# A change to a kernel

A Trainium2 kernel in Tile for eight cores. Each change is traced through the code before it is run; then its result is given, and at the end why.

## The inputs

From the reference program:

~~~python
D_MODEL = 2048
BATCH = 1
SEQ = 256
DEPTH = 1
HEAD_DIM = 128
MIX_WIDTH = D_MODEL
NSA_HEADS = MIX_WIDTH // 2 // HEAD_DIM
NSA_KV_GROUPS = 2
NSA_HPG = NSA_HEADS // NSA_KV_GROUPS
MOBA_HEADS = MIX_WIDTH // 2 // HEAD_DIM
CMP_LEN = 32
CMP_STRIDE = 16
CMP_HIDDEN = HEAD_DIM
SEL_LEN = 64
SEL_TOPK = 16
WINDOW = 512
MOBA_BLOCK = 256
MOBA_TOPK = 3
D_FF = 4 * D_MODEL
ROPE_THETA = 10000.0
EPS = 1e-6
NSA_Q_CHUNK = 64
MOBA_Q_CHUNK = 16
NSA_Q_W = NSA_HEADS * HEAD_DIM
NSA_KV_W = NSA_KV_GROUPS * HEAD_DIM
NSA_GATE_W = 3 * NSA_HEADS
MOBA_W = MOBA_HEADS * HEAD_DIM
IN_WIDTHS = (NSA_Q_W,) + (NSA_KV_W,) * 6 + (NSA_GATE_W, MOBA_W, MOBA_W, MOBA_W)
IN_COLS = sum(IN_WIDTHS)
kernel_name = 'hymba_nsa_moba_sandwich_adaln_block'
_drawn_inputs = setup_float32
def setup_float32(seed: int = 0) -> dict:
    key = jax.random.key(0)
    ks = jax.random.split(key, 18)
    nrm = lambda k, shape, s: jax.random.normal(k, shape, jnp.float32) * s
    L = DEPTH
    return {
        'x': nrm(ks[0], (BATCH, SEQ, D_MODEL), 1.0),
        'c': nrm(ks[1], (BATCH, D_MODEL), 1.0),
        'w_ada': nrm(ks[2], (L, D_MODEL, 6 * D_MODEL), 0.5 * D_MODEL ** -0.5),
        'b_ada': nrm(ks[3], (L, 6 * D_MODEL), 0.01),
        'pre_norm_mix': 1.0 + nrm(ks[4], (L, D_MODEL), 0.05),
        'post_norm_mix': 1.0 + nrm(ks[5], (L, D_MODEL), 0.05),
        'w_in': nrm(ks[6], (L, D_MODEL, IN_COLS), D_MODEL ** -0.5),
        'cmp_k_pos': nrm(ks[7], (L, CMP_LEN, HEAD_DIM), 0.1),
        'cmp_k_w1': nrm(ks[8], (L, CMP_LEN * HEAD_DIM, CMP_HIDDEN), (CMP_LEN * HEAD_DIM) ** -0.5),
        'cmp_k_w2': nrm(ks[9], (L, CMP_HIDDEN, HEAD_DIM), CMP_HIDDEN ** -0.5),
        'cmp_v_pos': nrm(ks[10], (L, CMP_LEN, HEAD_DIM), 0.1),
        'cmp_v_w1': nrm(ks[11], (L, CMP_LEN * HEAD_DIM, CMP_HIDDEN), (CMP_LEN * HEAD_DIM) ** -0.5),
        'cmp_v_w2': nrm(ks[12], (L, CMP_HIDDEN, HEAD_DIM), CMP_HIDDEN ** -0.5),
        'w_o': nrm(ks[13], (L, MIX_WIDTH, D_MODEL), MIX_WIDTH ** -0.5),
        'pre_norm_ffn': 1.0 + nrm(ks[14], (L, D_MODEL), 0.05),
        'post_norm_ffn': 1.0 + nrm(ks[15], (L, D_MODEL), 0.05),
        'w_up': nrm(ks[16], (L, D_MODEL, D_FF), D_MODEL ** -0.5),
        'w_down': nrm(ks[17], (L, D_FF, D_MODEL), D_FF ** -0.5),
    }
def setup_float32(seed=0):
    import zlib
    import numpy as np
    out = dict(_drawn_inputs(seed))
    spreads = {}
    factors = {'b_ada': 3.394,
     'pre_norm_mix': 4.004,
     'post_norm_mix': 3.463,
     'cmp_k_pos': 8.0,
     'cmp_v_pos': 9.184,
     'pre_norm_ffn': 3.57,
     'post_norm_ffn': 3.918}
    for name, (base, spread) in spreads.items():
        noise = np.random.default_rng([zlib.crc32(name.encode()), seed]).standard_normal(out[name].shape)
        drawn = base * np.exp(spread * noise) if base else spread * noise
        out[name] = __import__('jax').numpy.asarray(drawn.astype(out[name].dtype))
    for name, factor in factors.items():
        out[name] = (out[name] * factor).astype(out[name].dtype)
    return out
def setup_inputs():
    return {k: jnp.asarray(v).astype(jnp.bfloat16) for k, v in setup_float32(0).items()}
~~~

## The kernel

This version passes the check below.

~~~python
import math
import ml_dtypes
import numpy as np
import concourse.bass as bass
from concourse import mybir
from concourse.libnrt import (
    TRN2_NUM_CORES_PER_NODE as NODE,
    PhysicalAddress,
    get_dma_mask_from_physical,
    logical_to_physical_core_id,
)
from concourse.kernels.custom_comms.operand import DstId, remote_transfer
BF = mybir.dt.bfloat16
F32 = mybir.dt.float32
AF = mybir.ActivationFunctionType
ALU = mybir.AluOpType
AX = mybir.AxisListType
ENG = mybir.EngineType
D = 2048
T = 256
DH = 128
EPS = 1e-6
NEG = -1e30
INV_RT_D = 1.0 / math.sqrt(D)
KV0, QM0, VM0 = 1024, 2584, 4632
def input_shard_spec():
    ax = ("core_a", "core_b", "hbm")
    return {"w_up": (None, None, ax), "w_down": (None, ax, None)}
def _routes(logical, node4, dsts, per):
    src = logical_to_physical_core_id(logical, node4, trn_type="TRN2")
    base = logical - logical % 8
    cand = [(d, logical_to_physical_core_id(base + d, node4, trn_type="TRN2")) for d in dsts]
    taken, out = 0, []
    for d, dst in sorted(cand, key=lambda c: get_dma_mask_from_physical(src, c[1]).bit_count()):
        free = get_dma_mask_from_physical(src, dst) & ~taken
        mine = [e for e in range(16) if free >> e & 1][:per]
        assert len(mine) == per
        mask = sum(1 << e for e in mine)
        taken |= mask
        pa = PhysicalAddress.from_phys(dst)
        out.append((d, DstId(rid=pa.rid, pnc=pa.pnc), mask))
    return out
def _tables():
    pos = np.arange(T, dtype=np.float32)
    inv = (10000.0 ** (-np.arange(0, DH, 2, dtype=np.float32) / DH)).astype(np.float32)
    ang = inv[:, None] * pos[None, :]
    cos = np.concatenate([np.cos(ang), np.cos(ang)], 0)
    sin = np.concatenate([-np.sin(ang), np.sin(ang)], 0)
    sc = DH ** -0.5
    rope = np.concatenate([cos, sin], 1).astype(np.float32)
    role = np.zeros((8, 128, 6), np.float32)
    role[0::2] = [1, 0, sc, 0, 0, 1]
    role[1::2] = [0, 1, 1, 0, sc, 0]
    role[6, :, 0:2] = [0, 1]
    p = np.arange(128)
    ident = np.eye(128)
    mask = np.where(p[None, :] <= p[:, None], 0.0, NEG)
    cm = np.zeros((128, 2, 16))
    for qt in range(2):
        for i in range(16):
            cm[:, qt, i] = np.where((16 * i + 31 <= qt * 128 + p) & (i < 15), 0.0, NEG)
    tok = p[:, None] % 16 == np.arange(16)[None, :]
    cb = np.concatenate([ident, mask, cm.reshape(128, 32), tok], 1).astype(ml_dtypes.bfloat16)
    bones = (p[:, None] // 8 == p[None, :] // 8).astype(np.float32)
    return rope, role, cb, bones
def kernel(tc, ins, outs):
    nc = tc.nc
    out = outs[0]
    rope_d, role_d, cb_d, bones_d = (
        nc.inline_tensor(a, name=n) for n, a in zip(["rope_tab", "role_tab", "cb_tab", "bones_tab"], _tables()))
    G = [list(range(8))]
    dep = mybir.DependencyInfo(mybir.DependencyClass.Sync, mybir.DependencyReason.DATA)
    chain = []
    window = [3]
    held = []
    def load(dst, src, small=False):
        h = nc.sync.dma_start(out=dst, in_=src)
        if small:
            return h
        if len(chain) >= window[0]:
            tc.add_manual_dep(h.ins, chain[-window[0]].ins.name, dep, reason="load window")
        while held:
            tc.add_manual_dep(h.ins, held.pop().ins.name, dep, reason="an exchange goes first")
        chain.append(h)
        return h
    with (
        tc.sbuf_pool(name="w", bufs=1) as wp,
        tc.sbuf_pool(name="a", bufs=1) as ap,
        tc.sbuf_pool(name="tmp", bufs=2) as tp,
        tc.sbuf_pool(name="w8", bufs=12) as w8,
        tc.psum_pool(name="pm", bufs=3) as pm,
        tc.psum_pool(name="pss", bufs=3) as ps_s,
        tc.psum_pool(name="pst", bufs=2) as ps_t,
    ):
        modall = ap.tile([128, 8, 4], F32, name="modall")
        modall2 = ap.tile([128, 8, 2], F32, name="modall2")
        modall4 = ap.tile([128, 8, 4], F32, name="modall4")
        modall3 = ap.tile([128, 8, 2], F32, name="modall3")
        kvr = ap.tile([128, 7, 272], BF, name="kvr")
        qkr = ap.tile([128, 4, 256], BF, name="qkr")
        call = ap.tile([128, 8, 32], F32, name="call")
        orx = [[ap.tile([128, 1024], BF, name=f"orx{h}{q}") for q in range(2)] for h in range(2)]
        hrx = [ap.tile([128, 8, 16, 16], BF, name=f"hrx{h}") for h in range(2)]
        drx = [[ap.tile([128, n], BF, name=f"drx{h}{q}") for q, n in enumerate(w_)]
               for h, w_ in enumerate([[1024, 1024], [1024, 512, 512]])]
        frx = [ap.tile([128, 8, 256], BF, name=f"frx{h}") for h in range(2)]
        shared = [modall, modall2, modall3, modall4, kvr, qkr, call, *orx[0], *orx[1], *hrx, *drx[0], *drx[1], *frx]
        nc.scalar.preload_act_table_set("natural_log_exp_and_others")
        for h in range(2):
            nc.gpsimd.memset(frx[h][:], 0.0)
        pid = nc.sync.partition_id()
        par = pid & 1
        pair = (pid >> 1) & 3
        quad = pid & 3
        def vload(dst, n, key):
            nc.sync.dma_start(out=dst[16 * n:16 * n + 16, :], in_=ins[key][0].rearrange("(k f) -> k f", k=16))
        vec1 = wp.tile([36, 128], BF, name="vec1")
        vec2 = wp.tile([56, 128], BF, name="vec2")
        x = w8.tile([128, 2, D], BF, name="w8")
        load(x[:, 0], ins["x"][0, 0:128, :])
        vload(vec1, 0, "c")
        vload(vec1, 1, "pre_norm_mix")
        def bload(dst, row, j):
            nc.sync.dma_start(out=dst[row:row + 2, :],
                              in_=ins["b_ada"][0, bass.ds(pid * 256 + 2048 * j, 256)].rearrange("(i f) -> i f", i=2))
        for j in range(2):
            bload(vec1, 32 + 2 * j, j)
        cb = wp.tile([128, 304], BF, name="cb")
        nc.sync.dma_start(out=cb[:], in_=cb_d[:, :])
        load(x[:, 1], ins["x"][0, 128:256, :])
        ident = cb[:, 0:128]
        cmask = cb[:, 128:256]
        kmask = cb[:, 256:288].rearrange("p (q i) -> p q i", q=2)
        sel = wp.tile([128, 8, 128], BF, name="sel")
        nc.gpsimd.memset(sel[:], 0.0)
        for c in range(8):
            nc.gpsimd.tensor_copy(sel[:, c].rearrange("p (t e) -> p t e", e=8)[:, :, c], cb[:, 288:304])
        wada = {}
        def load_ada(j, cuts=(0, 8, 16)):
            if cuts[0] == 0:
                wada[j] = w8.tile([128, 16, 256], BF, name="w8")
            v = ins["w_ada"][0, :, bass.ds(pid * 256 + 2048 * j, 256)].rearrange("(k p) c -> p k c", p=128)
            for a_, b_ in zip(cuts, cuts[1:]):
                load(wada[j][:, a_:b_], v[:, a_:b_])
        load_ada(0)
        load_ada(1, (0, 8, 13, 16))
        wc = {}
        offs = [pid * 256 + KV0, par * 1024 + pair * 256 + QM0, ((pid + 1) & 1) * VM0 + pair * 256]
        def load_in(s, q):
            if q == 0:
                wc[s] = w8.tile([128, 16, 256], BF, name="w8")
            v = ins["w_in"][0, :, bass.ds(offs[s], 256)].rearrange("(k p) c -> p k c", p=128)
            load(wc[s][:, 8 * q:8 * q + 8], v[:, 8 * q:8 * q + 8])
        xsT = [w8.tile([128, 8, T], F32, name="w8") for _ in range(2)]
        hT = w8.tile([128, 16, T], BF, name="w8")
        load_in(0, 0)
        wu, wd = [], []
        wuv = ins["w_up"][0].rearrange("(k p) c -> p k c", p=128)
        wdv = ins["w_down"][0].rearrange("(k p) c -> p k c", p=128)
        def load_up(n):
            m, q = divmod(n, 2)
            if q == 0:
                wu.append(w8.tile([128, 16, 256], BF, name="w8"))
            load(wu[m][:, 8 * q:8 * q + 8], wuv[:, 8 * q:8 * q + 8, 256 * m:256 * m + 256])
        def load_down():
            n = len(wd)
            w = w8.tile([128, 8, 512], BF, name="w8")
            wd.append(w)
            for q in range(2):
                load(w[:, 4 * q:4 * q + 4], wdv[:, 4 * q:4 * q + 4, 512 * n:512 * n + 512])
        with (
            tc.collective(replica_groups=G, shared_outs=[t[:] for t in shared], sems=26) as cc,
            tc.manual_schedule(engines={ENG.PE, ENG.SP}),
        ):
            sems = iter(cc.sems)
            eps = ap.tile([128, 1], F32, name="eps")
            one = ap.tile([1, 1], BF, name="one")
            ones = ap.tile([128, 128], F32, name="ones")
            csrc = ap.tile([128, 2, 16], F32, name="csrc")
            with tc.manual_schedule(engines={ENG.DVE}):
                nc.vector.memset(eps[:], EPS)
                vpid = nc.vector.partition_id()
                vq = vpid & 3
                vg = ((vpid >> 2) & 1) * 4
                nc.vector.memset(one[:], 1.0)
                nc.vector.memset(ones[:], 1.0)
                nc.vector.memset(csrc[:], 0.0)
            def inv_sqrt(dst, src):
                lg = tp.tile([128, 1], F32, name="lg")
                nc.scalar.activation(lg[:], src, AF.Ln, bias=eps[:])
                nc.scalar.activation(dst, lg[:], AF.Exp, scale=-0.5)
            def gather(dst, src):
                sem = next(sems)
                inc = cc.remote_dma_broadcast_einops(dst, src, remote_sem=sem, repeat="R p f -> S p R f")
                cc.wait_inc(sem, inc, acquire=[dst])
            def alltoall(dst, src):
                sem = next(sems)
                inc = cc.remote_dma_broadcast_einops(dst, src, remote_sem=sem, rearrange="R (S t) f -> S (R t) f",
                                                     sizes={"t": 16})
                cc.wait_inc(sem, inc, acquire=[dst])
            ss = ap.tile([128, 2], F32, name="ss")
            rstd = ap.tile([128, 2], F32, name="rstd")
            diag = ap.tile([128, 2, 128], F32, name="diag")
            rstdB = ap.tile([128, 2, 128], F32, name="rstdB")
            for q in range(2):
                sqx = tp.tile([128, D], BF, name="osrc")
                nc.scalar.activation(sqx[:], x[:, q], AF.Square, scale=INV_RT_D, accum_out=ss[:, q:q + 1])
                inv_sqrt(rstd[:, q:q + 1], ss[:, q:q + 1])
                nc.vector.tensor_scalar(diag[:, q], ident, rstd[:, q:q + 1], None, op0=ALU.mult)
            pv = ps_t.tile([128, 36], BF, name="pt")
            nc.tensor.transpose(pv[:], vec1[:], ident[0:36, 0:36])
            px = {}
            for q in range(2):
                for g in range(2):
                    px[q, g] = (ps_s.tile([128, 8, 128], BF, name="sc") if q and g else pm.tile([128, 8, 128], BF, name="mm"))
                    for k in range(8):
                        nc.tensor.transpose(px[q, g][:, k], x[:, q, 1024 * g + 128 * k:1024 * g + 128 * k + 128], ident)
            vt = ap.tile([128, 36], F32, name="vt")
            nc.vector.tensor_copy(vt[:], pv[:])
            pre_m = vt[:, 16:32]
            ec = ap.tile([128, 16], F32, name="ec")
            nc.scalar.activation(ec[:], vt[:, 0:16], AF.Exp, scale=-1.0)
            nc.vector.tensor_scalar(ec[:], ec[:], 1.0, None, op0=ALU.add)
            nc.vector.reciprocal(ec[:], ec[:])
            sil = ap.tile([128, 16], BF, name="sil")
            nc.vector.tensor_mul(sil[:], ec[:], vt[:, 0:16])
            for q in range(2):
                pb_ = ps_t.tile([128, 128], F32, name="pt")
                nc.tensor.matmul(pb_[:], lhsT=ones[:], rhs=diag[:, q], start=True, stop=True)
                nc.scalar.copy(rstdB[:, q], pb_[:])
                for g in range(2):
                    nc.vector.tensor_mul(xsT[g][:, :, 128 * q:128 * q + 128], px[q, g][:],
                                         rstdB[:, q].unsqueeze(1).broadcast_to([128, 8, 128]))
            def warm(src, widths):
                scratch = pm.tile([128, 512], F32, name="mm")
                for w_ in widths:
                    nc.tensor.matmul(scratch[:, 0:w_], lhsT=ident, rhs=src[:].rearrange("p a b -> p (a b)")[:, 0:w_],
                                     start=True, stop=True)
            def ada(j, wide=44, ks=range(16)):
                pa = ps_t.tile([128, 2, wide], F32, name="pt")
                for i in range(2):
                    for k in ks:
                        blocks(pa[:, i], j, i, [k], ks[0], ks[-1])
                return pa[:, :, 0]
            def blocks(dst, j, i, ks, first=0, last=15):
                for k in ks:
                    nc.tensor.matmul(dst, lhsT=wada[j][:, k, 128 * i:128 * i + 128],
                                     rhs=sil[:, k:k + 1].broadcast_to([128, dst.shape[1]]),
                                     start=(k == first), stop=(k == last))
            ms1 = ap.tile([128, 4], F32, name="ms1")
            pa0 = ps_t.tile([128, 3, 32], F32, name="pt")
            pa1 = ps_t.tile([128, 32], F32, name="pt")
            for i in range(2):
                blocks(pa0[:, i], 0, i, range(16))
            for ks in [range(8), range(8, 13), range(13, 16)]:
                blocks(pa0[:, 2], 1, 0, ks)
                blocks(pa1[:], 1, 1, ks)
            nc.vector.tensor_add(ms1[:, 3:4], pa1[:, 0:1], vt[:, 35:36])
            held.append(nc.vector.tensor_add(ms1[:, 0:3], pa0[:, :, 0], vt[:, 32:35]))
            gather(modall[:], ms1[:])
            warm(x, [512] * 4)
            load_in(0, 1)
            rope = wp.tile([128, 512], F32, name="rope")
            load(rope[:], rope_d[:, :])
            role = wp.tile([128, 6], F32, name="role")
            load(role[:], role_d[bass.ds(pid, 1), :, :].rearrange("o p c -> p (o c)"), small=True)
            cpos = wp.tile([16, 128], BF, name="cpos")
            for s, n in enumerate("kv"):
                load(cpos[8 * s:8 * s + 8, :], ins[f"cmp_{n}_pos"][0, bass.ds(quad * 8, 8), :], small=True)
            load_in(2, 0)
            load_in(2, 1)
            load_in(1, 0)
            load_in(1, 1)
            am = ap.tile([128, 8, 2], F32, name="am")
            nc.vector.scalar_tensor_tensor(am[:], modall[:, :, 2:4], 1.0, pre_m.rearrange("p (r i) -> p r i", i=2),
                                           op0=ALU.add, op1=ALU.mult)
            for k in range(16):
                a_, b_ = am[:, k // 2, k % 2:k % 2 + 1], modall[:, k // 2, k % 2:k % 2 + 1]
                if k % 3 == 1:
                    nc.scalar.activation(hT[:, k], xsT[k // 8][:, k % 8], AF.Identity, scale=a_, bias=b_)
                else:
                    nc.vector.tensor_scalar(hT[:, k], xsT[k // 8][:, k % 8], a_, b_, op0=ALU.mult, op1=ALU.add)
            rtab = []
            for s in range(3):
                rt = wp.tile([128, 2, 256], F32, name=f"rtab{s}")
                nc.gpsimd.tensor_scalar(rt[:, 0], rope[:, 0:256], role[:, 2 * s:2 * s + 1], role[:, 2 * s + 1:2 * s + 2],
                                        op0=ALU.mult, op1=ALU.add)
                nc.gpsimd.tensor_scalar(rt[:, 1], rope[:, 256:512], role[:, 2 * s:2 * s + 1], None, op0=ALU.mult)
                rtab.append(rt)
            ys = {}
            def project(s, between=None):
                y = ap.tile([128, 2, 256], BF, name=f"prj{s}")
                ys[s] = y
                pcs = [pm.tile([128, 256], F32, name="mm") for _ in range(2)]
                steps = [(i, k) for i in range(2) for k in range(16)]
                if s == 0:
                    steps.sort(key=lambda step: step[1])
                for n, (i, k) in enumerate(steps):
                    nc.tensor.matmul(pcs[i][:], lhsT=wc[s][:, k, 128 * i:128 * i + 128], rhs=hT[:, k],
                                     start=(k == 0), stop=(k == 15))
                    if k < 15:
                        continue
                    pc = pcs[i]
                    half = tp.tile([128, 256], F32, name="half")
                    nc.scalar.copy(half[0:64], pc[64:128])
                    nc.scalar.copy(half[64:128], pc[0:64])
                    t1 = tp.tile([128, 256], F32, name="t1")
                    nc.vector.tensor_mul(t1[:], pc[:], rtab[s][:, 0])
                    nc.vector.tensor_mul(half[:], half[:], rtab[s][:, 1])
                    done = nc.vector.tensor_add(y[:, i], t1[:], half[:])
                    if between and i == 0:
                        between()
                return done
            sent = []
            def settle(r):
                if sent:
                    slot, counts, src = sent[0]
                    if counts[r]:
                        cc.wait_inc(slot, counts[r], acquire_for_writing=[src], block_collective=True)
            def arms():
                for arm in tc.SwitchCoreId([ENG.Pool], n=4 * NODE):
                    r = arm.logical % 8
                    settle(r)
                    yield arm, r
            def send(s):
                y = ys[s]
                sem, mine = next(sems), next(sems)
                for arm, r in arms():
                    if s == 0:
                        if r < 7:
                            cc.remote_dma_fused([
                                remote_transfer(dst_ids=[did], dma_engine_mask=m, remote_sem=sem.sem,
                                                src=y[:, d // 4 if r < 6 else 0], dst=kvr[:, r, 0:256])
                                for d, did, m in _routes(arm.logical, arm.node_id_4 & 1, list(range(8)), 2)], local_sem=mine)
                    else:
                        slot = (r & 1) + 2 * (s - 1)
                        cc.remote_dma_fused([
                            remote_transfer(dst_ids=[did], dma_engine_mask=m, remote_sem=sem.sem,
                                            src=y[:, d & 1], dst=qkr[:, slot])
                            for d, did, m in _routes(arm.logical, arm.node_id_4 & 1, [r & 6, r | 1], 8)], local_sem=mine)
                sent[:] = [(mine, [16 if s or r < 7 else 0 for r in range(8)], y[:])]
                cc.wait_inc(sem, 14 if s == 0 else 16, acquire=[kvr[:] if s == 0 else qkr[:, 2 * s - 2:2 * s]],
                            expected_ns=2000)
            held.append(project(0))
            send(0)
            cw1 = wp.tile([128, 2, 8, 128], BF, name="cw1")
            cw2 = wp.tile([128, 2, 128], BF, name="cw2")
            for s, n in enumerate("kv"):
                load(cw2[:, s], ins[f"cmp_{n}_w2"][0], small=True)
                load(cw1[:, s], ins[f"cmp_{n}_w1"][0, bass.ds(quad * 1024, 1024), :].rearrange("(l p) c -> p l c", p=128))
            V = [ap.tile([128, 2, 128], BF, name=f"V{b}") for b in range(3)]
            def values(b, srcv):
                pvt = ps_t.tile([128, 2, 128], BF, name="pt")
                for q in range(2):
                    nc.tensor.transpose(pvt[:, q], srcv[:, 128 * q:128 * q + 128], ident)
                nc.scalar.copy(V[b][:], pvt[:])
            qn, qm = qkr[:, 3], qkr[:, 0]
            keys = [kvr[:, 2], kvr[:, 4], qkr[:, 1]]
            kc = ap.tile([128, 16], BF, name="kc")
            vc = ap.tile([16, 128], BF, name="vc")
            nm = [ap.tile([128, 4], F32, name=f"nm{h}") for h in range(2)]
            sm = [ap.tile([128, 4], F32, name=f"sm{h}") for h in range(2)]
            nm3 = ap.tile([128, 2], F32, name="nm3")
            sm3 = ap.tile([128, 2], F32, name="sm3")
            place, P, PT = {}, {}, {}
            for h in range(2):
                for b in range(4):
                    P[h, b] = ap.tile([128, 128 * (h + 1) if b < 3 else 16], BF, name=f"P{h}{b}")
                    PT[h, b] = ap.tile([128, h + 1, 128], BF, name=f"PT{h}{b}")
            def score(h, b, where):
                w = 128 * (h + 1)
                qs = slice(128 * h, 128 * h + 128)
                place[h, b] = where
                if b < 3:
                    nc.tensor.matmul(where, lhsT=(qm if b == 2 else qn)[:, qs], rhs=keys[b][:, 0:w], start=True, stop=False)
                    nc.tensor.matmul(where[:, w - 128:w], lhsT=ident, rhs=cmask, start=False, stop=True)
                else:
                    nc.tensor.matmul(where, lhsT=qn[:, qs], rhs=kc[:], start=True, stop=False)
                    nc.tensor.matmul(where, lhsT=ident, rhs=kmask[:, h], start=False, stop=True)
            def lows(dst, src):
                nc.vector.tensor_reduce(dst, src, AX.X, ALU.max, negate=True)
            def power(h, b):
                if b < 3:
                    n_, s_ = nm[h][:, b:b + 1], sm[h][:, b:b + 1]
                else:
                    n_, s_ = nm3[:, h:h + 1], sm3[:, h:h + 1]
                nc.scalar.activation(P[h, b][:], place[h, b], AF.Exp, bias=n_, accum_out=s_)
            def weigh(h, b):
                p_ = P[h, b][:]
                if b == 2:
                    nc.vector.tensor_scalar(p_, p_, sm[h][:, 2:3], None, op0=ALU.mult)
                elif b == 3:
                    nc.vector.tensor_scalar(p_, p_, sm3[:, h:h + 1], gt[:, h, 0:1], op0=ALU.mult, op1=ALU.mult)
                else:
                    nc.vector.tensor_scalar(p_, p_, sm[h][:, b:b + 1], gt[:, h, b + 1:b + 2], op0=ALU.mult, op1=ALU.mult)
            def flip(h, b):
                pT = ps_t.tile([128, h + 1, 128], BF, name="pt")
                if b == 3:
                    nc.tensor.transpose(pT[0:16, 0], P[h, b][:], ident)
                    nc.vector.tensor_copy(PT[h, b][0:16, 0], pT[0:16, 0])
                    return
                for k in range(h + 1):
                    nc.tensor.transpose(pT[:, k], P[h, b][:, 128 * k:128 * k + 128], ident)
                if b in (0, 2):
                    nc.scalar.copy(PT[h, b][:], pT[:])
                else:
                    nc.vector.tensor_copy(PT[h, b][:], pT[:])
            def mix(h):
                pn = ps_t.tile([128, 2, 128], F32, name="pt")
                for k in range(h + 1):
                    nc.tensor.matmul(pn[:, 1], lhsT=V[2][:, k], rhs=PT[h, 2][:, k], start=(k == 0), stop=(k == h))
                for b in range(2):
                    for k in range(h + 1):
                        nc.tensor.matmul(pn[:, 0], lhsT=V[b][:, k], rhs=PT[h, b][:, k], start=(b == 0 and k == 0), stop=False)
                nc.tensor.matmul(pn[:, 0], lhsT=vc[:], rhs=PT[h, 3][0:16, 0], start=False, stop=True)
                oT = ap.tile([128, 2, 128], BF, name=f"oT{h}")
                nc.scalar.copy(oT[:], pn[:])
                return oT
            waiting = []
            def out_proj(h, oT, osrc, n, later=False, by=None):
                pw = pm.tile([128, 512], F32, name="mm")
                for s in range(2):
                    nc.tensor.matmul(pw[:], lhsT=oT[:, s], rhs=wo[:, s, 512 * n:512 * n + 512],
                                     start=(s == 0), stop=(s == 1))
                def evacuate():
                    if n % 2:
                        done = nc.scalar.copy(osrc[:, 512 * n:512 * n + 512], pw[:])
                        alltoall(orx[h][n // 2][:], osrc[:, 1024 * (n // 2):1024 * (n // 2) + 1024])
                    elif by is not None:
                        done = by.copy(osrc[:, 512 * n:512 * n + 512], pw[:])
                    else:
                        done = nc.vector.tensor_copy(osrc[:, 512 * n:512 * n + 512], pw[:])
                    return done
                if later:
                    waiting.append(evacuate)
                else:
                    return evacuate()
            wo = w8.tile([128, 2, D], BF, name="w8")
            def load_wo(s, q=None):
                cols = slice(0, D) if q is None else slice(1024 * q, 1024 * q + 1024)
                load(wo[:, s, cols], ins["w_o"][0, bass.ds(pid * 128 + 1024 * s, 128), cols])
            ms2 = ap.tile([128, 2], F32, name="ms2")
            ms4 = ap.tile([128, 4], F32, name="ms4")
            vt2 = ap.tile([128, 56], F32, name="vt2")
            post_m, pre_f, post_f = (vt2[:, 16 * n:16 * n + 16].rearrange("p (r i) -> p r i", i=2) for n in range(3))
            def rows(va, vb, name):
                wide = ap.tile([128, 2, 16, 8], BF, name=name + "w")
                for i in range(2):
                    nc.vector.tensor_mul(wide[:, i], va[:, :, i].unsqueeze(1).broadcast_to([128, 16, 8]),
                                         vb[:, :, i].unsqueeze(1).broadcast_to([128, 16, 8]))
                yield
                pr_ = ps_t.tile([128, 2, 128], BF, name="pt")
                for i in range(2):
                    nc.tensor.transpose(pr_[:, i], wide[:, i].rearrange("p t c -> p (t c)"), ident)
                r_ = ap.tile([128, 256], F32, name=name)
                nc.scalar.copy(r_[:], pr_[:].rearrange("p i f -> p (i f)"))
                yield r_
            def fold(parts, pf=None, only=None):
                if pf is None:
                    pf = ps_s.tile([128, 256], F32, name="sc")
                cols = [p_[:, 256 * c:256 * c + 256] for p_ in parts for c in range(p_.shape[1] // 256)]
                for c in only or range(8):
                    nc.tensor.matmul(pf[:], lhsT=sel[:, c], rhs=cols[c], start=(c == 0), stop=(c == 7))
                return pf
            def sumsq(src, name):
                jk = tp.tile([128, 256], F32, name="jk")
                sq = ap.tile([128, 1], F32, name=name)
                nc.scalar.activation(jk[:], src, AF.Square, scale=INV_RT_D, accum_out=sq[:])
                return sq
            def across(sq, name):
                pq = ps_t.tile([128, 1], F32, name="pt")
                nc.tensor.matmul(pq[:], lhsT=bones[:], rhs=sq[:], start=True, stop=True)
                rs = ap.tile([128, 1], F32, name=name)
                inv_sqrt(rs[:], pq[:])
                return rs
            af = ap.tile([128, 8, 2], F32, name="af")
            x2 = [ap.tile([128, 256], F32, name=f"x2{h}") for h in range(2)]
            st = [ap.tile([128, 4], F32, name=f"st{h}") for h in range(2)]
            pfs = {}
            def own_square(h):
                jk = tp.tile([128, 256], F32, name="jk")
                nc.scalar.activation(jk[:], xown[:, h], AF.Square, scale=INV_RT_D, accum_out=st[h][:, 3:4])
            def post(h):
                fold(orx[h], pfs[h], range(4, 8))
                pf = pfs[h]
                jk = tp.tile([128, 256], F32, name="jk")
                nc.scalar.activation(jk[:], pf[:], AF.Square, scale=INV_RT_D, accum_out=st[h][:, 0:1])
                yield
                u = tp.tile([128, 256], F32, name="pn")
                nc.vector.tensor_mul(u[:], pf[:], gpm[:])
                jk2 = tp.tile([128, 256], F32, name="jk2")
                nc.vector.tensor_tensor_reduce(jk2[:], u[:], xown[:, h], 2.0 / D, 0.0, ALU.mult, ALU.add, st[h][:, 1:2])
                jk = tp.tile([128, 256], F32, name="jk")
                nc.scalar.activation(jk[:], u[:], AF.Square, scale=INV_RT_D, accum_out=st[h][:, 2:3])
                pq = pm.tile([128, 4], F32, name="mm")
                nc.tensor.matmul(pq[:], lhsT=bones[:], rhs=st[h][:], start=True, stop=True)
                yield
                r1 = ap.tile([128, 1], F32, name=f"r1{h}")
                st2 = {h: ap.tile([128, 2], F32, name=f"sq{h}")}
                lg = tp.tile([128, 1], F32, name="lg")
                nc.scalar.activation(lg[:], pq[:, 0:1], AF.Ln, bias=eps[:])
                nc.scalar.copy(st2[h][:], pq[:, 1::2])
                nc.scalar.activation(r1[:], lg[:], AF.Exp, scale=-0.5)
                m = ap.tile([128, 2], F32, name=f"m{h}")
                nc.scalar.activation(m[:, 0:1], pq[:, 2:3], AF.Identity, scale=r1[:], bias=st2[h][:, 0:1])
                nc.scalar.activation(m[:, 1:2], m[:, 0:1], AF.Relu, scale=r1[:], bias=st2[h][:, 1:2])
                r2 = ap.tile([128, 1], F32, name=f"r2{h}")
                inv_sqrt(r2[:], m[:, 1:2])
                nc.vector.scalar_tensor_tensor(x2[h][:], u[:], r1[:], xown[:, h], op0=ALU.mult, op1=ALU.add)
                yield
                ub = tp.tile([128, 256], BF, name="u")
                nc.vector.tensor_scalar(ub[:], x2[h][:], r2[:], None, op0=ALU.mult)
                yield
                pu = ps_t.tile([128, 2, 16, 8], BF, name="pt")
                for i in range(2):
                    nc.tensor.transpose(pu[:, i].rearrange("p t c -> p (t c)"), ub[:, 128 * i:128 * i + 128], ident)
                v1 = tp.tile([128, 8, 2, 16], F32, name="v1")
                hsrc = ap.tile([128, 8, 2, 16], BF, name=f"hsrc{h}")
                nc.vector.tensor_mul(v1[:], pu[:].rearrange("p i t c -> p c i t"),
                                     af[:].unsqueeze(3).broadcast_to([128, 8, 2, 16]))
                done = nc.vector.tensor_add(hsrc[:], v1[:], modall4[:, :, 0:2].unsqueeze(3).broadcast_to([128, 8, 2, 16]))
                gather(hrx[h][:].rearrange("p r k t -> p r (k t)"), hsrc[:].rearrange("p c i t -> p (c i t)"))
                yield done
            def busy(n):
                warm(hT, [512] * n)
            fT = [ap.tile([128, 8, 128], BF, name=f"fT{h}") for h in range(2)]
            pus = {}
            sent1 = []
            def up(h, m, between={}, wait=False):
                if m % 4 == 0:
                    pus[h, m // 4] = pm.tile([128, 4, 128], F32, name="mm")
                pu = pus[h, m // 4]
                for k in range(16):
                    for stage in between.get(k, ()):
                        sent1[:] = [next(stage)]
                    nc.tensor.matmul(pu[:, m % 4].rearrange("p (r t) -> p r t", r=8),
                                     lhsT=wu[m // 2][:, k, 128 * (m % 2):128 * (m % 2) + 128], rhs=hrx[h][:, :, k],
                                     start=(k == 0), stop=(k == 15))
                if m % 4 == 3 and not wait:
                    square(h, m)
            def square(h, m):
                rl = tp.tile([128, 4, 128], F32, name="rl")
                nc.scalar.activation(rl[:], pus[h, m // 4][:], AF.Relu)
                nc.vector.tensor_mul(fT[h][:, m - 3:m + 1], rl[:], rl[:])
            hands = tc.manual_schedule(engines={ENG.DVE, ENG.Activation})
            with hands:
                held.append(project(2))
                send(2)
                mine3 = ap.tile([128, 3], BF, name="mine3")
                nc.vector.tensor_copy(mine3[:], ident[:, bass.ds(vpid * 3, 3)])
                load_wo(0, 0)
                load_wo(0, 1)
                for n, key in enumerate(["post_norm_mix", "pre_norm_ffn", "post_norm_ffn"]):
                    vload(vec2, n, key)
                for j in range(2, 6):
                    bload(vec2, 44 + 2 * j, j)
                bones = wp.tile([128, 128], F32, name="bones")
                load(bones[:], bones_d[:, :], small=True)
                xown = wp.tile([128, 2, 256], BF, name="xown")
                for h in range(2):
                    load(xown[:, h], ins["x"][0, bass.ds(pid * 16 + 128 * h, 16), :].rearrange("t (c f) -> (t c) f", c=8),
                         small=True)
                pp = pm.tile([128, 16], BF, name="mm")
                nc.tensor.transpose(pp[:], cpos[:], ident[0:16, 0:16])
                posT = ap.tile([128, 2, 8], BF, name="posT")
                nc.vector.tensor_copy(posT[:], pp[:].rearrange("p (s l) -> p s l", s=2))
                blk = ap.tile([128, 2, 8, 15], BF, name="blk")
                win = kvr[:, 0:2, bass.ds(vq * 8, 240)].rearrange("p s (i l) -> p s l i", l=16)[:, :, 0:8, :]
                nc.vector.tensor_add(blk[:], win, posT[:].unsqueeze(3).broadcast_to([128, 2, 8, 15]))
                yq = project(1)
                pk = pm.tile([128, 2, 16], F32, name="mm")
                for s in range(2):
                    for l in range(8):
                        nc.tensor.matmul(pk[:, s, 0:15], lhsT=cw1[:, s, l], rhs=blk[:, s, l], start=(l == 0), stop=(l == 7))
                held.append(nc.scalar.copy(csrc[:, :, 0:15], pk[:, :, 0:15]))
                gather(call[:], csrc[:].rearrange("p s i -> p (s i)"))
                send(1)
                load_wo(1, 0)
                s0 = ps_s.tile([128, 288], F32, name="sc")
                s1 = ps_s.tile([128, 2, 256], F32, name="sc")
                s2 = ps_s.tile([128, 384], F32, name="sc")
                values(0, kvr[:, 3])
                values(1, kvr[:, 5])
                for b in range(2):
                    score(0, b, s0[:, 128 * b:128 * b + 128])
                pg = pm.tile([128, 2, 4], F32, name="mm")
                for q in range(2):
                    nc.tensor.matmul(pg[:, q, 0:3], lhsT=kvr[:, 6, 128 * q:128 * q + 128], rhs=mine3[:],
                                     start=True, stop=True)
                for b in range(2):
                    score(1, b, s1[:, b])
                busy(5)
                gt = ap.tile([128, 2, 4], F32, name="gt")
                hid = ap.tile([128, 32], F32, name="hid")
                eh = ap.tile([128, 32], F32, name="eh")
                hb = ap.tile([128, 2, 16], BF, name="hb")
                lows(nm[0][:, 0:2], s0[:, 0:256].rearrange("p (b k) -> p b k", b=2))
                power(0, 0)
                nc.scalar.activation(gt[:, :, 0:3], pg[:, :, 0:3], AF.Exp, scale=-1.0)
                nc.vector.tensor_reduce(hid[:], call[:, bass.ds(vg, 4), :].rearrange("p r f -> p f r"), AX.X, ALU.add)
                nc.scalar.activation(eh[:], hid[:], AF.Exp, scale=-1.0)
                held.append(yq)
                load_wo(1, 1)
                load_ada(2)
                load_ada(3)
                load_ada(4, (0, 4))
                power(0, 1)
                lows(nm[1][:, 0:2], s1[:])
                nc.vector.tensor_scalar(eh[:], eh[:], 1.0, None, op0=ALU.add)
                nc.vector.reciprocal(eh[:], eh[:])
                nc.vector.tensor_mul(hb[:].rearrange("p s i -> p (s i)"), eh[:], hid[:])
                nc.vector.tensor_scalar(gt[:, :, 0:3], gt[:, :, 0:3], 1.0, None, op0=ALU.add)
                nc.vector.reciprocal(gt[:, :, 0:3], gt[:, :, 0:3])
                power(1, 0)
                pcv = pm.tile([128, 256], F32, name="mm")
                nc.tensor.matmul(pcv[:, 0:16], lhsT=cw2[:, 0], rhs=hb[:, 0], start=True, stop=True)
                nc.tensor.matmul(pcv[0:16, 128:256], lhsT=hb[:, 1], rhs=cw2[:, 1], start=True, stop=True)
                nc.vector.reciprocal(sm[0][:, 0:2], sm[0][:, 0:2])
                weigh(0, 0)
                nc.vector.tensor_copy(kc[:], pcv[:, 0:16])
                weigh(0, 1)
                nc.scalar.copy(vc[:], pcv[0:16, 128:256])
                power(1, 1)
                score(0, 2, s2[:, 0:128])
                score(1, 2, s2[:, 128:384])
                for h in range(2):
                    score(h, 3, s0[:, 256 + 16 * h:272 + 16 * h])
                flip(0, 0)
                flip(0, 1)
                lows(nm[0][:, 2:3], place[0, 2])
                power(0, 2)
                lows(nm3[:], s0[:, 256:288].rearrange("p (h i) -> p h i", h=2))
                nc.vector.tensor_scalar(nm3[:], nm3[:], 1e20, None, op0=ALU.min)
                power(0, 3)
                power(1, 3)
                pv2 = pm.tile([128, 56], BF, name="mm")
                nc.tensor.transpose(pv2[:], vec2[:], ident[0:56, 0:56])
                nc.vector.tensor_copy(vt2[:], pv2[:])
                values(2, qkr[:, 2])
                busy(4)
                nc.vector.reciprocal(sm[0][:, 2:3], sm[0][:, 2:3])
                weigh(0, 2)
                flip(0, 2)
                busy(1)
                def norm3(h):
                    nc.vector.tensor_scalar(sm3[:, h:h + 1], sm3[:, h:h + 1], 1e-30, None, op0=ALU.max)
                    nc.vector.reciprocal(sm3[:, h:h + 1], sm3[:, h:h + 1])
                    weigh(h, 3)
                norm3(0)
                nc.vector.reciprocal(sm[1][:, 0:2], sm[1][:, 0:2])
                weigh(1, 0)
                flip(0, 3)
                oT0 = mix(0)
                weigh(1, 1)
                lows(nm[1][:, 2:3], place[1, 2])
                flip(1, 0)
                osrc = [tp.tile([128, D], BF, name="osrc") for _ in range(2)]
                out_proj(0, oT0, osrc[0], 0)
                out_proj(0, oT0, osrc[0], 1)
                power(1, 2)
                norm3(1)
                flip(1, 1)
                out_proj(0, oT0, osrc[0], 2)
                nc.vector.reciprocal(sm[1][:, 2:3], sm[1][:, 2:3])
                weigh(1, 2)
                flip(1, 3)
                held.append(out_proj(0, oT0, osrc[0], 3))
                ms4h = ap.tile([128, 2], F32, name="ms4h")
                load_ada(4, (4, 8, 16))
                nc.vector.tensor_add(ms2[:], ada(2), vt2[:, 48:50])
                load_up(0)
                load_up(1)
                gather(modall2[:], ms2[:])
                flip(1, 2)
                for h in range(2):
                    pfs[h] = ps_s.tile([128, 256], F32, name="sc")
                fold(orx[0], pfs[0], range(4))
                oT1 = mix(1)
                own_square(0)
                gpms = rows(modall2, post_m, "gpm")
                next(gpms)
                p0, p1 = post(0), post(1)
                next(p0)
                gpm = next(gpms)
                pa3 = ada(3)
                pa4 = ada(4, ks=range(8))
                next(p0)
                own_square(1)
                nc.vector.tensor_add(ms4[:, 0:2], pa3, vt2[:, 50:52])
                nc.vector.tensor_add(ms4h[:], pa4, vt2[:, 52:54])
                held.append(nc.vector.tensor_add(ms4[:, 2:4], ms4h[:], ada(4, ks=range(8, 16))))
                gather(modall4[:], ms4[:])
                load_up(2)
                next(p0)
                next(p0)
                out_proj(1, oT1, osrc[1], 0, by=nc.scalar)
                out_proj(1, oT1, osrc[1], 1)
                out_proj(1, oT1, osrc[1], 2, later=True)
                nc.vector.scalar_tensor_tensor(af[:], modall4[:, :, 2:4], 1.0, pre_f, op0=ALU.add, op1=ALU.mult)
                next(p0)
                waiting.pop()()
                held.append(out_proj(1, oT1, osrc[1], 3))
                for n in range(3, 8):
                    load_up(n)
                busy(4)
                fold(orx[1], pfs[1], range(4))
                up(0, 0)
                next(p1)
                up(0, 1)
                up(0, 2, {8: [p1]})
                next(p1)
                next(p1)
                up(0, 3, wait=True)
                up(0, 4, {12: [p1]})
                square(0, 3)
                up(0, 5)
            held.append(sent1[0])
            for _ in range(4):
                load_down()
            for h, m in [(0, 6), (0, 7), (1, 0), (1, 1), (1, 2), (1, 3), (1, 4), (1, 5), (1, 6), (1, 7)]:
                up(h, m)
            load_ada(5)
            dsrc = [tp.tile([128, D], BF, name="osrc") for h in range(2)]
            def down(h, n, between=()):
                pd = pm.tile([128, 512], F32, name="mm")
                for m in range(8):
                    if m == 4:
                        for stage in between:
                            next(stage)
                    nc.tensor.matmul(pd[:], lhsT=fT[h][:, m], rhs=wd[n][:, m], start=(m == 0), stop=(m == 7))
                to = dsrc[h][:, 512 * n:512 * n + 512]
                if n == 3:
                    nc.vector.tensor_copy(to[:, 0:256], pd[:, 0:256])
                    done = nc.scalar.copy(to[:, 256:512], pd[:, 256:512])
                else:
                    done = nc.scalar.copy(to, pd[:]) if n % 2 else nc.vector.tensor_copy(to, pd[:])
                if h == 1 and n >= 2:
                    alltoall(drx[h][n - 1][:], to)
                elif n % 2:
                    alltoall(drx[h][n // 2][:], dsrc[h][:, 512 * n - 512:512 * n + 512])
                return done
            def final(h):
                pf = fold(drx[h])
                sq = sumsq(pf[:], f"sd{h}")
                yield
                r3 = across(sq, f"r3{h}")
                yield
                t_ = tp.tile([128, 256], F32, name="pn")
                nc.vector.tensor_mul(t_[:], pf[:], gpf[:])
                fsrc = ap.tile([128, 256], BF, name=f"fsrc{h}")
                nc.vector.scalar_tensor_tensor(fsrc[:], t_[:], r3[:], x2[h][:], op0=ALU.mult, op1=ALU.add)
                yield
                sem = next(sems)
                mine = next(sems)
                for arm, r in arms():
                    cc.remote_dma_fused([
                        remote_transfer(dst_ids=[did], dma_engine_mask=m, remote_sem=sem.sem,
                                        src=fsrc[:], dst=frx[h][:, r])
                        for d, did, m in _routes(arm.logical, arm.node_id_4 & 1, [0], 8)], local_sem=mine)
                    if r == 0:
                        cc.wait_inc(sem, 64, acquire=[frx[h][:]], expected_ns=2000)
                    if h == 1:
                        cc.wait_inc(mine, 8, acquire_for_writing=[fsrc[:]], block_collective=True)
                sent[:] = [(mine, [8] * 8, fsrc[:])]
                nc.sync.dma_start(
                    out=out[0, 128 * h:128 * h + 128, :].rearrange("(r t) (c f) -> (t c) r f", r=8, c=8),
                    in_=frx[h][:])
                yield
            ms3 = ap.tile([128, 2], F32, name="ms3")
            f0, f1 = final(0), final(1)
            with tc.manual_schedule(engines={ENG.DVE, ENG.Activation}):
                for n in range(4):
                    down(0, n)
                nc.vector.tensor_add(ms3[:], ada(5), vt2[:, 54:56])
                gather(modall3[:], ms3[:])
                gpfs = rows(modall3, post_f, "gpf")
                down(1, 0)
                next(gpfs)
                next(f0)
                gpf = next(gpfs)
                down(1, 1, [f0, f0, f0])
                down(1, 2)
                down(1, 3)
                next(f1)
                next(f1)
                next(f1)
                next(f1)
~~~

## The check

Each version is built for the chip and then run in the instruction-level simulator with its race detector on. The run must end, and the outputs must be finite and agree with the reference within bounds. A version can fail by a data race, a semaphore race, a deadlock, NaN or inf, wrong values, a read of memory that it has not written, or a refusal by the build. The simulator fills memory that was never written with NaN and refuses most reads of bytes that still belong to an earlier tile. Tile gives a tile its slot at its first write; tiles of one tag take their slots in the order in which the code first writes them, while other ready work may be reordered; a deadlock over slots is found when the kernel is built.

## Change 1, to the kernel above

~~~diff
--- before.py
+++ after.py
@@ -114,17 +114,12 @@
         quad = pid & 3
         def vload(dst, n, key):
             nc.sync.dma_start(out=dst[16 * n:16 * n + 16, :], in_=ins[key][0].rearrange("(k f) -> k f", k=16))
-        vec1 = wp.tile([36, 128], BF, name="vec1")
-        vec2 = wp.tile([56, 128], BF, name="vec2")
+        vec1 = wp.tile([32, 128], BF, name="vec1")
+        vec2 = wp.tile([48, 128], BF, name="vec2")
         x = w8.tile([128, 2, D], BF, name="w8")
         load(x[:, 0], ins["x"][0, 0:128, :])
         vload(vec1, 0, "c")
         vload(vec1, 1, "pre_norm_mix")
-        def bload(dst, row, j):
-            nc.sync.dma_start(out=dst[row:row + 2, :],
-                              in_=ins["b_ada"][0, bass.ds(pid * 256 + 2048 * j, 256)].rearrange("(i f) -> i f", i=2))
-        for j in range(2):
-            bload(vec1, 32 + 2 * j, j)
         cb = wp.tile([128, 304], BF, name="cb")
         nc.sync.dma_start(out=cb[:], in_=cb_d[:, :])
         load(x[:, 1], ins["x"][0, 128:256, :])
@@ -135,6 +130,10 @@
         nc.gpsimd.memset(sel[:], 0.0)
         for c in range(8):
             nc.gpsimd.tensor_copy(sel[:, c].rearrange("p (t e) -> p t e", e=8)[:, :, c], cb[:, 288:304])
+        brow = wp.tile([12, 128], BF, name="brow")
+        nc.sync.dma_start(out=brow[:].rearrange("(j i) f -> j i f", i=2),
+                          in_=ins["b_ada"][0].rearrange("(j c) -> j c", j=6)[:, bass.ds(pid * 256, 256)]
+                          .rearrange("j (i f) -> j i f", i=2))
         wada = {}
         def load_ada(j, cuts=(0, 8, 16)):
             if cuts[0] == 0:
@@ -207,15 +206,15 @@
                 nc.scalar.activation(sqx[:], x[:, q], AF.Square, scale=INV_RT_D, accum_out=ss[:, q:q + 1])
                 inv_sqrt(rstd[:, q:q + 1], ss[:, q:q + 1])
                 nc.vector.tensor_scalar(diag[:, q], ident, rstd[:, q:q + 1], None, op0=ALU.mult)
-            pv = ps_t.tile([128, 36], BF, name="pt")
-            nc.tensor.transpose(pv[:], vec1[:], ident[0:36, 0:36])
+            pv = ps_t.tile([128, 32], BF, name="pt")
+            nc.tensor.transpose(pv[:], vec1[:], ident[0:32, 0:32])
             px = {}
             for q in range(2):
                 for g in range(2):
                     px[q, g] = (ps_s.tile([128, 8, 128], BF, name="sc") if q and g else pm.tile([128, 8, 128], BF, name="mm"))
                     for k in range(8):
                         nc.tensor.transpose(px[q, g][:, k], x[:, q, 1024 * g + 128 * k:1024 * g + 128 * k + 128], ident)
-            vt = ap.tile([128, 36], F32, name="vt")
+            vt = ap.tile([128, 32], F32, name="vt")
             nc.vector.tensor_copy(vt[:], pv[:])
             pre_m = vt[:, 16:32]
             ec = ap.tile([128, 16], F32, name="ec")
@@ -250,13 +249,17 @@
             ms1 = ap.tile([128, 4], F32, name="ms1")
             pa0 = ps_t.tile([128, 3, 32], F32, name="pt")
             pa1 = ps_t.tile([128, 32], F32, name="pt")
+            pbr = pm.tile([128, 12], BF, name="mm")
+            nc.tensor.transpose(pbr[:], brow[:], ident[0:12, 0:12])
+            bias = ap.tile([128, 12], F32, name="bias")
+            nc.vector.tensor_copy(bias[:], pbr[:])
             for i in range(2):
                 blocks(pa0[:, i], 0, i, range(16))
             for ks in [range(8), range(8, 13), range(13, 16)]:
                 blocks(pa0[:, 2], 1, 0, ks)
                 blocks(pa1[:], 1, 1, ks)
-            nc.vector.tensor_add(ms1[:, 3:4], pa1[:, 0:1], vt[:, 35:36])
-            held.append(nc.vector.tensor_add(ms1[:, 0:3], pa0[:, :, 0], vt[:, 32:35]))
+            nc.vector.tensor_add(ms1[:, 3:4], pa1[:, 0:1], bias[:, 3:4])
+            held.append(nc.vector.tensor_add(ms1[:, 0:3], pa0[:, :, 0], bias[:, 0:3]))
             gather(modall[:], ms1[:])
             warm(x, [512] * 4)
             load_in(0, 1)
@@ -441,7 +444,7 @@
                 load(wo[:, s, cols], ins["w_o"][0, bass.ds(pid * 128 + 1024 * s, 128), cols])
             ms2 = ap.tile([128, 2], F32, name="ms2")
             ms4 = ap.tile([128, 4], F32, name="ms4")
-            vt2 = ap.tile([128, 56], F32, name="vt2")
+            vt2 = ap.tile([128, 48], F32, name="vt2")
             post_m, pre_f, post_f = (vt2[:, 16 * n:16 * n + 16].rearrange("p (r i) -> p r i", i=2) for n in range(3))
             def rows(va, vb, name):
                 wide = ap.tile([128, 2, 16, 8], BF, name=name + "w")
@@ -552,8 +555,6 @@
                 load_wo(0, 1)
                 for n, key in enumerate(["post_norm_mix", "pre_norm_ffn", "post_norm_ffn"]):
                     vload(vec2, n, key)
-                for j in range(2, 6):
-                    bload(vec2, 44 + 2 * j, j)
                 bones = wp.tile([128, 128], F32, name="bones")
                 load(bones[:], bones_d[:, :], small=True)
                 xown = wp.tile([128, 2, 256], BF, name="xown")
@@ -633,8 +634,8 @@
                 nc.vector.tensor_scalar(nm3[:], nm3[:], 1e20, None, op0=ALU.min)
                 power(0, 3)
                 power(1, 3)
-                pv2 = pm.tile([128, 56], BF, name="mm")
-                nc.tensor.transpose(pv2[:], vec2[:], ident[0:56, 0:56])
+                pv2 = pm.tile([128, 48], BF, name="mm")
+                nc.tensor.transpose(pv2[:], vec2[:], ident[0:48, 0:48])
                 nc.vector.tensor_copy(vt2[:], pv2[:])
                 values(2, qkr[:, 2])
                 busy(4)
@@ -667,7 +668,7 @@
                 held.append(out_proj(0, oT0, osrc[0], 3))
                 ms4h = ap.tile([128, 2], F32, name="ms4h")
                 load_ada(4, (4, 8, 16))
-                nc.vector.tensor_add(ms2[:], ada(2), vt2[:, 48:50])
+                nc.vector.tensor_add(ms2[:], ada(2), bias[:, 4:6])
                 load_up(0)
                 load_up(1)
                 gather(modall2[:], ms2[:])
@@ -686,8 +687,8 @@
                 pa4 = ada(4, ks=range(8))
                 next(p0)
                 own_square(1)
-                nc.vector.tensor_add(ms4[:, 0:2], pa3, vt2[:, 50:52])
-                nc.vector.tensor_add(ms4h[:], pa4, vt2[:, 52:54])
+                nc.vector.tensor_add(ms4[:, 0:2], pa3, bias[:, 6:8])
+                nc.vector.tensor_add(ms4h[:], pa4, bias[:, 8:10])
                 held.append(nc.vector.tensor_add(ms4[:, 2:4], ms4h[:], ada(4, ks=range(8, 16))))
                 gather(modall4[:], ms4[:])
                 load_up(2)
@@ -771,7 +772,7 @@
             with tc.manual_schedule(engines={ENG.DVE, ENG.Activation}):
                 for n in range(4):
                     down(0, n)
-                nc.vector.tensor_add(ms3[:], ada(5), vt2[:, 54:56])
+                nc.vector.tensor_add(ms3[:], ada(5), bias[:, 10:12])
                 gather(modall3[:], ms3[:])
                 gpfs = rows(modall3, post_f, "gpf")
                 down(1, 0)
~~~

### Trace

1. The diff, hunk by hunk.
 - `vec1` shrinks from [36,128] to [32,128] and `vec2` from [56,128] to [48,128], both in pool `wp`; `bload` and its two calls for j = 0, 1 go.
 - New `brow` [12,128] BF in `wp`, filled by one DMA on `nc.sync` from `b_ada`.
 - `pv` and `vt` shrink to 32 columns; the identity slice becomes `ident[0:32, 0:32]`.
 - New `pbr` [128,12] BF, pool `pm`, tag `mm`; a transpose of `brow`; new `bias` [128,12] F32 in `ap`; a DVE copy. `ms1` reads `bias[:, 0:4]`.
 - `vt2` shrinks to 48 columns; the four calls `bload(vec2, 44 + 2 * j, j)` go.
 - `pv2` shrinks to 48 columns with `ident[0:48, 0:48]`.
 - `ms2`, `ms4`, `ms4h` and `ms3` read `bias` columns 4:6, 6:8, 8:10 (also 8:10 through `ms4h`) and 10:12.

2. Shrunken vectors. `vload` writes rows 16n to 16n+15. For `vec1`, n = 0 and 1 fill rows 0..31, all 32. For `vec2`, n = 0, 1, 2 fill rows 0..47, all 48. The transposes therefore read only written rows. `pre_m = vt[:, 16:32]`, `vt[:, 0:16]` and the `post_m`, `pre_f`, `post_f` slices end at 32 and 48. Is any old bias column still read? Old uses were 32:35, 35:36, 48:50, 50:52, 52:54 and 54:56; each has a replacement in the diff. Closed.

3. Source indices. `w_ada` has 6 × 2048 columns, so `b_ada[0]` holds 12288 elements, and `"(j c) -> j c"` with j = 6 gives c = 2048. The slice at `pid * 256` and the split i = 2 give element 2048j + 256·pid + 128i + f. The old `bload` read `pid * 256 + 2048 * j` with the same split. For pid = 7, j = 5 the last element is 10240 + 1792 + 255 = 12287, in bounds. Intended row 2j + i becomes column 2j + i of `bias`: j = 0 gives 0, 1; j = 1 gives 2, 3; j = 2 gives 4, 5; j = 5 gives 10, 11. `pa0[:, 2]` is block j = 1, i = 0 and meets column 2; `pa1` meets column 3. The index map is right if each row of `brow` arrives where intended.

4. Destination of the new DMA: `out=brow[:].rearrange("(j i) f -> j i f", i=2)`. With a row of R = 128 elements, the written pattern is [2R, 6], [R, 2], [1, 128]. Dim 0 steps two partitions; the second dim steps a whole row, meaning one partition. Does that second step reach the next partition? The Trainium skill's DMA page says that for an SBUF-side pattern whose non-leading dim steps whole partitions, its own example being a view `(k p) f -> p k f`, the kernel builds and runs but mis-addresses: the partition comes from dim 0 only and later steps are applied inside that partition's row. The exempt case is a destination walked through a DGE shape register; no printed line sets one up for this store.

5. Run under that rule, counting bytes from the start of `brow` in a partition. j = 0, i = 0: partition 0, bytes 0..255. j = 0, i = 1: partition 0 again, bytes 256..511, past the tensor's 256-byte row. j = 2: partition 4, both runs. j = 5: partition 10, both runs. So partitions 0, 2, 4, 6, 8, 10 get their i = 0 rows, and partitions 1, 3, 5, 7, 9, 11 get nothing. No other printed line writes `brow`.
 Could the two leading dims fuse to [R, 12] before the descriptors are made? Arithmetically they could, since 2R = 2 × R. The source leading dims have steps 2048 and 128 and do not fuse the same way, so a fusion would have to be done on the destination alone. The printed lines do not show whether that happens; this remains an uncertainty in the result.

6. First reader of those rows: `nc.tensor.transpose(pbr[:], brow[:], ident[0:12, 0:12])`. It reads all 12 partitions, including the six odd ones. Tile orders it after the DMA by the tile dependency, but the wait only proves that the descriptors landed. The odd rows would be memory that this tile never received. `pbr` columns 1, 3, ..., 11 then carry fill, and the copy into `bias` reads them. Bytes 256..511 of the even partitions belong to padding or a neighbour in `wp`; which, the printed lines do not fix, so a stray overwrite is possible in addition.

7. New PSUM tile. Tag `mm` has 3 slots. `px[0,0]`, `px[0,1]` and `px[1,0]` take all three; `px[1,1]` is in `sc`. `pbr` is the fourth `mm` tile and needs the release of `px[0,0]`, whose reader is the DVE multiply into `xsT[0]` for q = 0. That needs `rstdB[:, 0]`, copied by ScalarE from `pb_`, whose matmul precedes the `pbr` transpose on PE. So no PE wait points at a later PE instruction. Next, `scratch` in `warm` needs `px[0,1]` released, likewise already enabled. Tag `pt` order stays `pv`, `pb_`, `pb_`, `pa0`, `pa1`; its first writes keep that order. No deadlock.

8. Operands of the transpose and copy. `brow` is 12 partitions by 128, the output is [128,12] BF. The PSUM page says that 2-byte transposes write slots in pairs; 12 is even and unit step, so each lands in place. VectorE may read bf16 from PSUM, and `bias` is F32 in SBUF. `tensor_add` takes one PSUM input (`pa0` or `pa1`) and one SBUF input. Legal. `pbr` sits alone in its `mm` slot, so the flag clearing of a transpose does not touch `pa0` or `pa1`.

9. Removed loads and neighbours. The removed `bload` calls used plain `nc.sync.dma_start` outside `chain` and `held`, so no window edge goes with them. `bias` is bufs = 1, written once by the copy and read until `ms3`; no later tile is declared under that name. The growth is 256 bytes for `brow` and 48 for `bias` before padding, less 36 bytes from the two smaller F32 vectors.

10. Weighing. Slots, indices, waits and operand rules close. One fault stands: the destination pattern of the `brow` DMA puts a whole-partition step in its second dim, and by the stated DMA rule the odd rows stay unwritten while the second halves run past the row. The unwritten odd rows are first read, on every schedule, at the first transpose of `brow`, before any possible wrong value downstream. NaN in `pbr` would be its consequence, and a collision with a `wp` neighbour only a possible extra. The doubt is whether the destination dims are fused before addressing, in which case the version is sound. The forecast is a read of memory never written, with substantial doubt.

Verdict before the run: it reads memory that it has not written, or goes out of bounds (chance of passing: 42 in 100).

### Result

The version read memory that it had not written, or went out of bounds.

~~~text
concourse.bass_interp.WorkerFailure: Worker process crashed during simulation: 1 (exit code 1), 2 (exit code 1), 3 (exit code 1), 4 (exit code 1), 5 (exit code 1), 6 (exit code 1), 7 (exit code 1), 8 (exit code 1)
Worker 1 raised ValueError: brow_159: access pattern [[256, 6], [1, 256]] at element offset 0, with 2-byte elements, spans bytes [0, 512) of each partition, counted from the tensor's first byte there, but the tensor's bytes there are [0, 256). On trn2 a run past the end does not wrap into the next partition: it lands on whatever is allocated after the tensor in the same one. Keep the access inside the tensor, or allocate one tensor that covers the whole range
(The other workers' errors are in this exception's `raised`, and on stderr.)
~~~

## Trying a fix

Steps 4 and 5 found it: `brow_159` is `brow`, and `[[256, 6], [1, 256]]` is their `i` step applied inside a partition, 512 bytes against a 256-byte row. The repair needs rows that dim 0 alone reaches; six 256-element rows also keep one DMA.

~~~diff
--- before.py
+++ after.py
@@ -131,8 +131,7 @@
         for c in range(8):
             nc.gpsimd.tensor_copy(sel[:, c].rearrange("p (t e) -> p t e", e=8)[:, :, c], cb[:, 288:304])
-        brow = wp.tile([12, 128], BF, name="brow")
-        nc.sync.dma_start(out=brow[:].rearrange("(j i) f -> j i f", i=2),
-                          in_=ins["b_ada"][0].rearrange("(j c) -> j c", j=6)[:, bass.ds(pid * 256, 256)]
-                          .rearrange("j (i f) -> j i f", i=2))
+        brow = wp.tile([6, 256], BF, name="brow")
+        nc.sync.dma_start(out=brow[:],
+                          in_=ins["b_ada"][0].rearrange("(j c) -> j c", j=6)[:, bass.ds(pid * 256, 256)])
         wada = {}
         def load_ada(j, cuts=(0, 8, 16)):
@@ -250,8 +249,9 @@
             pa0 = ps_t.tile([128, 3, 32], F32, name="pt")
             pa1 = ps_t.tile([128, 32], F32, name="pt")
-            pbr = pm.tile([128, 12], BF, name="mm")
-            nc.tensor.transpose(pbr[:], brow[:], ident[0:12, 0:12])
+            pbr = pm.tile([128, 2, 6], BF, name="mm")
+            for i in range(2):
+                nc.tensor.transpose(pbr[:, i], brow[:, 128 * i:128 * i + 128], ident[0:6, 0:6])
             bias = ap.tile([128, 12], F32, name="bias")
-            nc.vector.tensor_copy(bias[:], pbr[:])
+            nc.vector.tensor_copy(bias[:].rearrange("p (j i) -> p i j", i=2), pbr[:])
             for i in range(2):
                 blocks(pa0[:, i], 0, i, range(16))
~~~

The DMA fills six partitions with 512 bytes each, all inside the new row. Each transpose writes six bf16 values, starting at byte 0 or 12, so pairs stay aligned. The copy puts half `i` of block `j` in column 2j + i, as every reader expects. The row grows by 256 bytes. The strided copy and a second fault hidden by the address error remain small risks; slot order is unchanged. Chance of passing: 88 in 100.

The patched version passed the check.

The run confirms that the six-row `brow`, the two transposes and the permuting copy build together and give matching outputs; no hunk was tested alone, and the patched version was not run on a chip. The patch cures the fault. It keeps the single bias DMA and adds no wait. It gives up the [12,128] layout and the single transpose, and `brow` takes 512 bytes of a partition in place of 256.

## Why change 1 failed

The rule that decides the case is on the Trainium skill's DMA page: an SBUF-side DMA takes its partition from dim 0 only, and later steps stay inside that partition. The last two dims of the destination, [128, 2] and [1, 128], are contiguous, so they form one run of 256 elements.

Before the change, `bload` wrote `dst[row:row + 2, :]`. Its split by `i` stood on the DRAM side, and the destination's dim 0 stepped one row.

The simulator refused the changed store; a chip would run it and mis-address it: the DMA page reports data landing in unrelated SBUF bytes on trn2. This kernel on a chip: not run.

The trace in hindsight. The forecast was right. Step 4 decided it, by the dim-0 rule; step 5's bytes 256..511 match the message.

Step 9, "less 36 bytes from the two smaller F32 vectors": `vt` loses 4 columns and `vt2` loses 8, so 12 × 4 = 48 bytes.

Step 10, "at the first transpose of `brow`": the reported pattern is the DMA's destination, so the run stopped on the store's overrun, not on the later read. Its "a collision with a `wp` neighbour only a possible extra" ranks second what the message reports.

The doubt in step 5 about fusing to [R, 12] is settled: the last two dims merged, and dim 0 kept its step of 256. The patched version's pass agrees with step 3's index map, since its copy puts half i of block j at column 2j + i.

To carry over. When a change splits the partition dim of an SBUF tile on either side of a DMA, compute the step of every dim after the first: if it is a whole number of rows and the count is above 1, that step stays in the same partition and leaves the tile. A destination walked through a DGE shape register is exempt.
